# A change to a kernel

A Trainium2 kernel in raw Bass. Each change is traced through the code before it is run; then its result is given, and at the end why.

## The inputs

From the reference program:

~~~python
D_MODEL = 1024
BATCH = 1
SEQ = 1024
DEPTH = 1
DEC_BATCH = 8
DEC_SEQ = 8
PAST_LEN = 4096
PAGE_SIZE = 128
ATT_HEADS = 8
N_KV_HEADS = 2
HEAD_DIM = 64
ATT_WIDTH = ATT_HEADS * HEAD_DIM
ROPE_THETA = 500000.0
IDX_HEADS = 8
IDX_DIM = 64
TOPK_MAX = 256
Q_BLOCK = 128
GDN_HEADS = 4
GDN_DK = 128
GDN_DV = 128
GDN_WIDTH = GDN_HEADS * GDN_DV
GDN_CONV_DIM = 2 * GDN_HEADS * GDN_DK + GDN_WIDTH
CONV_K = 4
GDN_CHUNK = 64
MIX_WIDTH = ATT_WIDTH + GDN_WIDTH
D_FF = 2816
LN_EPS = 1e-5
NORM_EPS = 1e-6
DEEP_ALPHA = (2 * DEPTH) ** 0.25
DEEP_BETA = (8 * DEPTH) ** -0.25
SPLITS = (ATT_WIDTH, N_KV_HEADS * HEAD_DIM, N_KV_HEADS * HEAD_DIM, IDX_HEADS * IDX_DIM, IDX_DIM, IDX_HEADS,
          GDN_CONV_DIM, GDN_WIDTH, GDN_HEADS, GDN_HEADS)
IN_WIDTH = sum(SPLITS)
SPLIT_POINTS = tuple(int(s) for s in np.cumsum(SPLITS)[:-1])
kernel_name = 'dsa_gdn_macaron_deepnorm_step'
~~~

The reference program's inputs, by name, type and shape:

~~~text
x_prompt: float32 [1, 1024, 1024]
x_sample: float32 [8, 8, 1024]
cache_k: float32 [1, 320, 128, 2, 64]
cache_v: float32 [1, 320, 128, 2, 64]
cache_kidx: float32 [1, 320, 128, 64]
state_gdn: float32 [1, 8, 4, 128, 128]
state_conv: float32 [1, 8, 3, 1536]
page_table: int32 [8, 32]
ffn1_w_gate: float32 [1, 1024, 2816]
ffn1_w_up: float32 [1, 1024, 2816]
ffn1_w_down: float32 [1, 2816, 1024]
ln1_g: float32 [1, 1024]
ln1_b: float32 [1, 1024]
w_in: float32 [1, 1024, 3408]
conv_w: float32 [1, 4, 1536]
a_log: float32 [1, 4]
dt_bias: float32 [1, 4]
gdn_norm_w: float32 [1, 128]
w_o: float32 [1, 1024, 1024]
ln2_g: float32 [1, 1024]
ln2_b: float32 [1, 1024]
ffn2_w_gate: float32 [1, 1024, 2816]
ffn2_w_up: float32 [1, 1024, 2816]
ffn2_w_down: float32 [1, 2816, 1024]
ln3_g: float32 [1, 1024]
ln3_b: float32 [1, 1024]
~~~

## The kernel

This version passes the check below. Parts that the changes do not touch are left out, as marked.

~~~python
from contextlib import ExitStack
import numpy as np
import concourse.bass as bass
from concourse import mybir
F32 = mybir.dt.float32
F32R = mybir.dt.float32r
BF16 = mybir.dt.bfloat16
I32 = mybir.dt.int32
ALU = mybir.AluOpType
ACT = mybir.ActivationFunctionType
AX = mybir.AxisListType
P = 128
D = 1024
KT = D // P
PROMPT = 1024
DEC_B, DEC_T = 8, 8
SAMPLE = DEC_B * DEC_T
NT = PROMPT + SAMPLE
SLICES = 3
SL = 364
USED = (SL, SL, NT - 2 * SL)
TP = SLICES * SL
TILES = 9
# ... lines 24 to 27 left out
LN_EPS = 1e-5
NORM_EPS = 1e-6
def tile_width(t):
    return P if t < PROMPT // P else SAMPLE
def slices(t):
    return [slice(s * SL, (s + 1) * SL) for s in range(t)]
class Scope:
    def __init__(self, nc, ctx, name, side="left"):
        self.nc, self.ctx, self.name, self.side = nc, ctx, name, side
    def sb(self, name, shape, dt=F32):
        return self.ctx.enter_context(self.nc.sbuf_tensor(f"{self.name}_{name}", shape, dt, side=self.side))
    def ps(self, name, shape, dt=F32):
        return self.ctx.enter_context(self.nc.psum_tensor(f"{self.name}_{name}", shape, dt))
    def sem(self, name):
        return self.nc.alloc_semaphore(f"{self.name}_{name}")
class Named(dict):
    def __init__(self, sc):
        super().__init__()
        self.sc = sc
    def __missing__(self, name):
        self[name] = self.sc.sem(name)
        return self[name]
def three_pass(pe, out, w_hi, w_lo, x_hi, x_lo, ks, start=True, stop=True):
    last = None
    for n, k in enumerate(ks):
        for p, (w, x) in enumerate(((w_hi, x_hi), (w_hi, x_lo), (w_lo, x_hi))):
            for s in range(SLICES):
                last = pe.matmul(out[:, s, 0:USED[s]], w(k), x(k)[:, s * SL:s * SL + USED[s]],
                                 start=start and n == 0 and p == 0, stop=stop and n == len(ks) - 1 and p == 2)
    return last
def load_tokens(nc, x_prompt, x_sample, ident, res, x_hi, x_lo, raws, w_gate, w_up):
    with ExitStack() as ctx:
        sc = Scope(nc, ctx, "load")
        rows = sc.sb("rows", [P, 2, D])
        turned = sc.ps("turned", [P, 2, KT, P])
        rows_in = [sc.sem("rows_in0"), sc.sem("rows_in1")]
        turned_done, hi_done, lo_done, res_done, pads = (sc.sem(n) for n in (
            "turned_done", "hi_done", "lo_done", "res_done", "pads"))
        block = ctx.enter_context(nc.Block())
        @block.sync
        def _(sp):
            for t in range(TILES):
                w = tile_width(t)
                src = x_prompt[0, t * P:(t + 1) * P, :] if t < TILES - 1 else x_sample.rearrange("b t d -> (b t) d")
                if t >= 2:
                    sp.wait_ge(turned_done, t - 1)
                sp.dma_start(rows[0:w, t % 2, :], src).then_inc(rows_in[t % 2], 16)
        @block.gpsimd
        def _(pool):
            load_first(pool, raws, w_gate, w_up, sc.sem("first_in"))
# ... lines 78 to 90 left out
        def _(act):
            for t in range(TILES):
                w, c = tile_width(t), t * P
                act.wait_ge(turned_done, t + 1)
                act.activation(x_hi[:, :, c:c + w], turned[:, t % 2, :, 0:w], ACT.Copy).then_inc(hi_done, 1)
        @block.vector
        def _(dve):
            for buf in (x_hi, x_lo, res):
                dve.memset(buf[:, :, NT:TP].bitcast(F32) if buf is not res else buf[:, :, NT:TP], 0.0)
            for t in range(TILES):
                w, c = tile_width(t), t * P
                dve.wait_ge(hi_done, t + 1)
                dve.tensor_scalar(res[:, :, c:c + w], turned[:, t % 2, :, 0:w], ALPHA, None,
                                  ALU.mult).then_inc(res_done, 1)
                dve.tensor_tensor(x_lo[:, :, c:c + w], turned[:, t % 2, :, 0:w],
                                  x_hi[:, :, c:c + w].bitcast(F32), ALU.subtract).then_inc(lo_done, 1)
def first_weights(sc, name):
    return {k: sc.sb(f"{name}_raw_{k}", [P, 1024]) for k in "gu"}
def load_first(eng, raws, w_gate, w_up, sem):
    for kind, w in (("g", w_gate), ("u", w_up)):
# ... lines 111 to 116 stand in the diff
    return sum((u in POOL_SHIFTS) == own for u in range(t))
def halves_before(t, half, own):
    g = t // 3 * 3
# ... lines 120 to 126 stand in the diff
        row_mean = sc.sb("row_mean", [P, 2])
        eps, table = sc.sb("eps", [P, 1]), sc.sb("table", [P, 1])
        var = sc.sb("var", [P, TILES])
        raw = dict(raws, d=sc.sb("raw_d", [P, 1024]))
        res_scaled, pads_set = sc.sem("res_scaled"), sc.sem("pads_set")
        hi = {k: sc.sb(f"hi_{k}", [P, 1024], F32R) for k in "gu"}
        lo = {k: sc.sb(f"lo_{k}", [P, 1024], F32R) for k in "gu"}
        d_hi = sc.sb("hi_d", [P, 2, 1024], F32R)
        d_lo = sc.sb("lo_d", [P, 2, 1024], F32R)
        act_buf = sc.sb("hidden", [P, 2, TP])
        h_hi = sc.sb("h_hi", [P, 2, 2, TP], F32R)
        h_lo = sc.sb("h_lo", [P, 2, 2, TP], F32R)
        ps_a = sc.ps("ps_a", [P, SLICES, 512])
        ps_b = sc.ps("ps_b", [P, SLICES, 512])
# ... lines 141 to 146 stand in the diff
            own_rows = sc.sb("y_rows", [P, 2, D])
            y_rows = [own_rows[:, 0, :], own_rows[:, 1, :], raw["d"][:, :], raw["g"][:, :], raw["u"][:, :],
                      act_buf[:, 0, 0:D], act_buf[:, 1, 0:D], total[:, 0:D]]
            y_rows.append(y_rows[1])
        raw_in = {k: sc.sem(f"raw_in_{k}") for k in "gud"}
        whi_done = {k: sc.sem(f"whi_done_{k}") for k in "gud"}
        wlo_done = {k: sc.sem(f"wlo_done_{k}") for k in "gud"}
        gate_filled, up_filled, down_filled = (sc.sem(n) for n in ("gate_filled", "up_filled", "down_filled"))
        silu_done, mul_done, hhi_done, hlo_done, added_a, added_b = (sc.sem(n) for n in (
            "silu_done", "mul_done", "hhi_done", "hlo_done", "added_a", "added_b"))
        filled = {"g": gate_filled, "u": up_filled}
        block = ctx.enter_context(nc.Block())
        def weight_block(w, n):
            return w[0, :, bass.ts(n, P)].rearrange("(k p) f -> p k f", p=P)
        def load(eng, kind, n, first):
            if not first:
                eng.wait_ge(wlo_done[kind], n)
            if kind == "d":
                src = w_down[0, bass.ts(n, P), :]
                dst = raw["d"][:, :]
            else:
                src = weight_block(w_gate if kind == "g" else w_up, n)
                dst = raw[kind][:, :].rearrange("p (k f) -> p k f", k=KT)
            eng.dma_start(dst, src).then_inc(raw_in[kind], 16)
        @block.sync
        def _(sp):
# ... lines 173 to 175 left out
            for k, kind in enumerate("gu"):
                sp.wait_ge(wlo_done[kind], FB)
                sp.dma_start(raw[kind][:, :], w_down[0, bass.ts(FB - 2 + k, P), :]).then_inc(raw_in[kind], 16)
            if store is not None:
                column_load(sp, g_col[:, :], g_vec, s["shift_in"])
                sp.dma_start(b_row[:, :], b_vec.partition_broadcast(P)[:, 0, :]).then_inc(s["shift_in"], 16)
                for t in STORE_ORDER:
# ... lines 183 to 187 left out
                    dst = y_prompt[0, t * P:(t + 1) * P, :] if t < TILES - 1 else y_sample.rearrange("b t d -> (b t) d")
                    sp.dma_start(dst, y_rows[t][0:w, :]).then_inc(s["first_out" if t == 1 else "rows_out"], 16)
                sp.wait_ge(s["first_out"], 16)
                sp.wait_ge(s["rows_out"], 16 * (TILES - 1))
        @block.gpsimd
        def _(pool):
# ... lines 194 to 199 stand in the diff
                    pool.wait_ge(s["rows_act"], 2 * n + 2)
                    pool.tensor_tensor(y_rows[t], y_rows[t], b_row[:, :], ALU.add).then_inc(s["shifted"], 1)
        @block.tensor
        def _(pe):
            def gates(g, par, first=False):
                for fb in range(2):
# ... lines 206 to 211 left out
                    three_pass(pe, ps_a, lambda k: hi["g"][:, k * P:(k + 1) * P],
                               lambda k: lo["g"][:, k * P:(k + 1) * P],
                               lambda k: x_hi[:, k], lambda k: x_lo[:, k], range(KT)).then_inc(gate_filled, 1)
# ... lines 215 to 224 left out
            def residual_means(parts):
                for i in parts:
                    if i == 0:
                        pe.wait_ge(s["residual_summed"], KT - 1)
                    if i == 2:
                        pe.wait_ge(s["centred"], 1)
                    pe.matmul(stat[:, i % 2, 0:SL], ones_mean[:, :], total[:, cols[i]], start=True, stop=True
                              ).then_inc(s["mean_done"], 1)
            def turn(group, half):
# ... lines 234 to 425 left out
        def _(dve):
# ... lines 427 to 444 left out
            def centre(i):
                dve.wait_ge(s["mean_done"], i + 1)
                dve.tensor_tensor(res[:, :, cols[i]], res[:, :, cols[i]],
                                  stat[:, i % 2, 0:SL].unsqueeze(1).to_broadcast([P, KT, SL]),
                                  ALU.subtract).then_inc(s["centred"], 1)
            def sum_squares(m):
                dve.wait_ge(s["squared"], m + 1)
                if m >= 2:
                    dve.wait_ge(s["squares_summed"], m - 1)
                dve.tensor_tensor(total[:, :], total[:, :], act_buf[:, m % 2, :], ALU.add
                                  ).then_inc(s["squares_summed"], 1)
            def invert():
                dve.wait_ge(s["var_done"], 1)
                dve.tensor_copy(var[:, :], stat[:, 1, 0:TILES]).then_inc(s["var_copied"], 1)
# ... lines 459 to 537 left out
            for ps in (ps_a, ps_b):
                dve.memset(ps[:, SLICES - 1, USED[-1]:SL], 0.0).then_inc(pads_set, 1)
            weight_lo("g", 0)
            weight_lo("u", 0)
            dve.memset(eps[:, :], LN_EPS).then_inc(s["eps_set"], 1)
            for k in range(1, KT):
                if weigh:
                    dve.wait_ge(res_scaled, k + 1)
                if k >= 2:
                    dve.wait_ge(s["residual_summed"], k - 1)
                dve.tensor_tensor(total[:, :], res[:, 0, :] if k == 1 else total[:, :], res[:, k, :], ALU.add
                                  ).then_inc(s["residual_summed"], 1)
            per_chunk(dve, gates, down, lambda: down_lo(0))
# ... lines 551 to 727 stand in the diff
        s = Named(sc)
        block = ctx.enter_context(nc.Block())
        @block.sync
# ... lines 731 to 741 stand in the diff
                act.wait_ge(s["scaled"], k + 1)
                act.activation(x_hi[:, k, :], res[:, k, :], ACT.Identity, bias=gb[:, 1, k:k + 1]
                               ).then_inc(s["hi_done"], 1)
                act.activation(res[:, k, :], res[:, k, :], ACT.Identity, bias=gb[:, 1, k:k + 1]
                               ).then_inc(s["made"], 1)
        @block.vector
        def _(dve):
            def scale(k):
                dve.scalar_tensor_tensor(res[:, k, :], res[:, k, :], gb[:, 0, k:k + 1], rstd[:, :],
                                         ALU.mult, ALU.mult).then_inc(s["scaled"], 1)
            def low(k):
                dve.wait_ge(s["hi_done"], k + 1)
                dve.wait_ge(s["made"], k + 1)
                dve.tensor_tensor(x_lo[:, k, :], res[:, k, :], x_hi[:, k, :].bitcast(F32), ALU.subtract)
            dve.wait_ge(s["gb_in"], 32)
            scale(0)
            for k in range(1, KT):
                scale(k)
                low(k - 1)
            low(KT - 1)
HD = 64
# ... lines 763 to 765 left out
QKV_BLOCKS = 12
W_Q, W_K, W_V, W_QI, W_KI, W_WI, W_QKV, W_Z, W_BA = 0, 512, 640, 768, 1280, 1344, 1352, 2888, 3400
ROT = HD // 4
# ... lines 769 to 777 left out
def rope_tables():
    half = ROT // 2
# ... lines 780 to 788 left out
def index_work():
# ... lines 790 to 792 left out
    for c, pair in enumerate(pairs):
        for h in range(0, 8, 2):
            for part, head in ((0, h), (1, h + 1), (0, h + 1), (1, h)):
                t, lo, hi = pair[part]
                work.append((2 * c + part, t, head, lo, hi))
    return work
INDEX_FROM, INDEX_TO = 7, 12
# ... lines 800 to 808 left out
        first = (n - INDEX_FROM) * 16 + 2 * k
# ... lines 810 to 823 left out
    before = {}
# ... lines 825 to 829 left out
        sc = Scope(nc, ctx, "proj")
        raw = sc.sb("raw", [P, 2, 1024])
        w_hi = sc.sb("w_hi", [P, 2, 1024], F32R)
        w_lo = sc.sb("w_lo", [P, 2, 1024], F32R)
# ... lines 834 to 845 left out
        sq = sc.sb("sq", [P, 2, NT])
# ... lines 847 to 850 left out
        ps = [sc.ps("ps_a", [P, SLICES, 512]), sc.ps("ps_b", [P, SLICES, 512])]
# ... lines 852 to 857 left out
        rows = shared[0:27, TILES * P + TP:TILES * P + TP + QKV_BLOCKS * P]
# ... lines 859 to 862 left out
        block = ctx.enter_context(nc.Block())
        arrived, total, vec_blocks = [], [0, 0], [0]
        for n, (kind, _, parts) in enumerate(plan):
# ... lines 866 to 1056 left out
            def square(j):
                act.wait_ge(s["silu_done"], j + 1)
                if j >= 2:
                    act.wait_ge(s["spare_made"], before[("sum", j - 2)] + 1)
                act.activation(sq[:, j % 2, :], stage[:, j % 2, 0:NT], ACT.Square).then_inc(s["squared"], 1)
# ... lines 1062 to 1291 left out
        sc = Scope(nc, ctx, "delta")
# ... lines 1293 to 1305 left out
        block = ctx.enter_context(nc.Block())
        @block.sync
        def _(sp):
            for c in range(n_chunks):
                if c >= 2:
                    sp.wait_ge(s["turned"], c - 1)
                sp.dma_start(cur[:, c % 2], qkv_in[:, :, c * P:(c + 1) * P]).then_inc(s[f"staged{c % 2}"], 16)
            sp.wait_ge(s["state_done"], n_chunks)
            sp.dma_start(state_out, state[:, :, :]).then_inc(s["state_stored"], 16)
            sp.wait_ge(s["state_stored"], 16)
# ... lines 1316 to 1694 left out
    cols = slice(PROMPT, NT)
    upper, strict, causal_t, levels = masks
    with ExitStack() as ctx:
        sc = Scope(nc, ctx, "sdelta")
# ... lines 1699 to 1720 left out
        block = ctx.enter_context(nc.Block())
        state_rows = state[:, :, :, :].rearrange("p b h v -> p (b h) v")
        @block.sync
        def _(sp):
            sp.dma_start(cur[:, :, :], qkv_in[:, :, cols]).then_inc(s["staged"], 16)
            sp.dma_start(state_rows, state_in.rearrange("b h k v -> k (b h) v")).then_inc(s["state_loaded"], 16)
            sp.wait_ge(s["o_done"], 1)
            sp.dma_start(o_out, o[:, :, :].rearrange("p h v -> p (h v)")).then_inc(s["stored"], 16)
            for h in range(GH):
                sp.wait_ge(s["state_added"], h + 1)
                sp.dma_start(state_out[:, h].rearrange("b k v -> k b v"), state[:, :, h, :]).then_inc(s["stored"], 16)
            sp.wait_ge(s["stored"], 16 * (GH + 1))
        @block.gpsimd
        def _(pool):
            for dst, src in later_tables:
                pool.dma_start(dst, src).then_inc(s["later_in"], 16)
# ... lines 1737 to 1855 left out
                dve.tensor_tensor(dst[:, :, :], src[0:n], over_cols(scale, P), ALU.mult).then_inc(s["scaled"], 1)
# ... lines 1857 to 1931 left out
    _, numbers = nc.values_load_multi_w_load_instructions(pages[0:1, slot:slot + 4], engines=(engine,))
# ... lines 1933 to 1943 left out
        sc = Scope(nc, ctx, "ixs")
        raw = sc.sb("raw", [P, bufs, 4, P])
# ... lines 1946 to 1955 left out
        turned = sc.ps("turned", [P, 2, 512])
        dots = sc.ps("dots", [P, 2, 512])
        total = sc.ps("total", [P, 2, 512])
# ... lines 1959 to 1962 left out
        block = ctx.enter_context(nc.Block())
# ... lines 1964 to 1972 left out
        def _(sp):
            for n in range(total_steps):
                load_step(sp, mybir.EngineType.SP, "sp", n)
        @block.gpsimd
        def _(pool):
            for n in range(total_steps):
                load_step(pool, mybir.EngineType.Pool, "pool", n)
# ... lines 1980 to 2106 left out
    cols = []
    for _, w, total, eng in items:
        a = eng == "act"
        cols.append([w - TOPK + 1, 2 * TOPK - 1 - w, 2 if a else 1, -total if a else 0])
    table = np.broadcast_to(np.array(cols, np.float32).T[None], (P, 4, len(cols)))
# ... lines 2112 to 2121 left out
        self.table, self.bits = sc.sb(f"{name}_table", [P, 4, n]), sc.sb(f"{name}_bits", [P, TOP_BITS + n], I32)
        self.found, self.cand, self.hit, self.low, self.high = (
            sc.sb(f"{name}_{i}", [P, n], I32) for i in ("found", "cand", "hit", "low", "high"))
# ... lines 2125 to 2127 left out
        t, w, _, _ = self.items[i]
# ... lines 2129 to 2176 left out
        found, low, high, hit = (x[:, :] for x in (self.found, self.low, self.high, self.hit))
# ... lines 2178 to 2217 left out
        self.parts = sc.sb(f"{name}_parts", [P, 2 * ACT_PARTS])
# ... lines 2219 to 2252 left out
    for k, (n, a, _) in enumerate(slots):
# ... lines 2254 to 2259 left out
        sc = Scope(nc, ctx, "att")
        probs = sc.sb("probs", [P, 2, 2, PROMPT])
        probs_t = sc.sb("probs_t", [P, 2, 2, 8, P])
        peak, low = sc.sb("peak", [P, 4]), sc.sb("low", [P, 4])
# ... lines 2264 to 2272 left out
        turned = sc.ps("turned", [P, 2, 4, P])
# ... lines 2274 to 2276 left out
        block = ctx.enter_context(nc.Block())
# ... lines 2278 to 2280 left out
        def _(sp):
            for i, t in enumerate(order + [TILES - 1]):
                cols = slice(t * P, t * P + tile_width(t))
                sp.dma_start(q[:, :, cols], q_in[:, :, cols].rearrange("j p c -> p j c")).then_inc(s[f"q_in{i}"], 16)
            sp.wait_ge(s[f"q_in{TILES - 1}"], 16)
# ... lines 2286 to 2512 left out
def attend_sample(nc, ident, cache_k, cache_v, q_in, k_t, v_tok, sel_bf, pages, bias_s, mix_hi, mix_lo):
    pairs, chunks, bufs, lag = DEC_B // 2, PAGES // 4, 4, 10
    total = pairs * chunks
    owner = {0: ("sp", "sp", "act", "sp"), 1: ("act", "pool", "pool", "pool")}
    with ExitStack() as ctx:
        sc = Scope(nc, ctx, "ats")
# ... lines 2519 to 2529 left out
        low = sc.sb("low", [P, 2])
        sums = sc.sb("sums", [P, 2, chunks + 1])
        norm = sc.sb("norm", [P, 2])
        out = sc.sb("out", [P, 2, HD])
        turned = sc.ps("turned", [P, 2, 512])
# ... lines 2535 to 2540 left out
        block = ctx.enter_context(nc.Block())
# ... lines 2542 to 2577 left out
        def _(sp):
            for j in range(4):
                sp.dma_start(q[:, j, :], q_in[j, :, PROMPT:NT]).then_inc(s["q_in"], 16)
            load_all(sp, mybir.EngineType.SP, "sp")
        @block.gpsimd
        def _(pool):
            load_all(pool, mybir.EngineType.Pool, "pool")
# ... lines 2585 to 2729 left out
        def _(dve):
# ... lines 2731 to 2774 left out
            def scale(p):
# ... lines 2776 to 2784 left out
                for b2 in range(2):
                    for kv in range(2):
                        rows = slice(b2 * HD + kv * 32, b2 * HD + kv * 32 + 32)
                        ins = dve.tensor_scalar(out[rows, :, :],
# ... lines 2789 to 2791 left out
            def lo(p):
                dve.wait_ge(s["hi_done"], p + 1)
                for e in range(2):
                    ins = dve.tensor_tensor(mix_view(mix_lo, half(e), p), out_view(half(e), e),
                                            mix_view(mix_hi, half(e), p).bitcast(F32), ALU.subtract)
                ins.then_inc(s["lo_done"], 1)
            for it in range(total + lag + 4):
# ... lines 2799 to 2801 left out
                if p >= 1 and c == 0:
                    scale(p - 1)
                if 0 <= it - lag < total:
                    copy_probs(it - lag)
                if 0 <= it - 1 < total:
                    read_tops(it - 1)
# ... lines 2808 to 2820 stand in the diff
        def _(sp):
# ... lines 2822 to 2833 stand in the diff
            for par in range(2):
                pool.wait_ge(s[f"raw_in{par}"], 48)
            for m in range(KT):
# ... lines 2837 to 2855 stand in the diff
                act.wait_ge(s["res_in"], 16 * KT)
# ... lines 2857 to 2869 stand in the diff
                dve.memset(bank[:, SLICES - 1, USED[-1]:SL], 0.0).then_inc(s["pads_set"], 1)
# ... lines 2871 to 2889 stand in the diff
    t = {"ident": np.eye(P, dtype=np.float32), "ones": np.ones((P, P), np.float32),
         "ones_mean": np.full((P, P), 1.0 / D, np.float32)}
    t["cos"], t["sin"] = rope_tables()
# ... lines 2893 to 2908 left out
        sc = Scope(nc, ctx, name)
        s = Named(sc)
        block = ctx.enter_context(nc.Block())
        @block.sync
        def _(sp):
            for dst, src in pairs:
                sp.dma_start(dst, src).then_inc(s["in"], 16)
            sp.wait_ge(s["in"], 16 * len(pairs))
        @block.vector
        def _(dve):
            for buf in zeros:
                dve.memset(buf[:, :, :], 0.0)
            dve.wait_ge(s["in"], 16 * len(pairs))
            for dst, src in casts:
                dve.tensor_copy(dst, src)
def decoder_step(nc, a, t, out):
    def dram(name, shape):
        return nc.dram_tensor(name, shape, F32).ap()
    q_d, z_d = (dram(n, [4, P, NT]) for n in ("scratch_q", "scratch_z"))
    res_d = dram("scratch_res", [KT, P, TP])
    qkv_d = dram("scratch_qkv", [P, QKV_BLOCKS, NT])
    o_d = dram("scratch_o", [TILES, P, GH * P])
    items_p, items_s = top_items()
# ... lines 2932 to 2937 stand in the diff
        with ExitStack() as keep:
            with ExitStack() as c1:
                m = Scope(nc, c1, "first")
                x_hi = m.sb("x_hi", [P, KT, TP], F32R)
                x_lo = m.sb("x_lo", [P, KT, TP], F32R)
                with ExitStack() as c2:
                    res = Scope(nc, c2, "first").sb("res", [P, KT, TP])
                    raws = first_weights(Scope(nc, c2, "first"), "ffn1")
                    rstd = Scope(nc, c2, "first").sb("rstd", [P, TP])
                    rstd_tok = Scope(nc, c2, "first").sb("rstd_tok", [P, TILES])
                    with nc.cleanup_on_exit():
                        load_tokens(nc, a["x_prompt"], a["x_sample"], ident, res, x_hi, x_lo, raws,
# ... lines 2950 to 2956 stand in the diff
                k_t, ki_t = r.sb("k_t", [P, TP]), r.sb("ki_t", [P, TP])
                v_tok = r.sb("v_tok", [P, TILES, P])
                wi_tok = r.sb("wi_tok", [P, TILES, 8])
# ... lines 2960 to 2976 left out
            with ExitStack() as c2:
# ... lines 2978 to 2982 left out
                squares = b.sb("squares", [P, TILES, GH])
                with ExitStack() as c3:
# ... lines 2985 to 3025 left out
                    mix_hi = m.sb("mix_hi", [P, KT, TP], F32R)
                    mix_lo = m.sb("mix_lo", [P, KT, TP], F32R)
                    q = Scope(nc, c3, "att").sb("q", [P, 4, NT])
                    with nc.cleanup_on_exit():
                        attend_prompt(nc, ident[:, :], ident_bf[:, :], later_bf[:, :], q, k_t, v_tok, top_s,
                                      bias_p, bias_s, mix_hi, mix_lo, a["gdn_norm_w"], q_d, z_d, o_d, squares)
                with nc.cleanup_on_exit():
                    attend_sample(nc, ident[:, :], a["cache_k"].rearrange("l n p k d -> l n p (k d)"),
                                  a["cache_v"].rearrange("l n p k d -> l n p (k d)"), q_d, k_t, v_tok, sel_bf, pages,
                                  bias_s, mix_hi, mix_lo)
        with ExitStack() as c2:
# ... lines 3037 to 3047 stand in the diff
                    store=(a["ln3_g"][0], a["ln3_b"], out["y_prompt"], out["y_sample"]))
_INS = ["x_prompt", "x_sample", "cache_k", "cache_v", "cache_kidx", "state_gdn", "state_conv", "page_table",
        "ffn1_w_gate", "ffn1_w_up", "ffn1_w_down", "ln1_g", "ln1_b", "w_in", "conv_w", "a_log", "dt_bias",
        "gdn_norm_w", "w_o", "ln2_g", "ln2_b", "ffn2_w_gate", "ffn2_w_up", "ffn2_w_down", "ln3_g", "ln3_b"]
_OUTS = {"y_prompt": (1, 1024, 1024), "y_sample": (8, 8, 1024), "k_prompt": (1, 1, 1024, 2, 64),
# ... lines 3053 to 3068 left out
~~~

## The check

Each version is built for the chip and then run in the instruction-level simulator with its race detector on. The run must end, and the outputs must be finite and agree with the reference within bounds. A version can fail by a data race, a semaphore race, a deadlock, NaN or inf, wrong values, a read of memory that it has not written, or a refusal by the build. The simulator fills memory that was never written with NaN and refuses most reads of bytes that still belong to an earlier tile.

## Change 1, to the kernel above

~~~diff
--- before.py
+++ after.py
@@ -111,6 +111,10 @@
         eng.dma_start(raws[kind][:, :].rearrange("p (k f) -> p k f", k=KT),
                       w[0, :, 0:P].rearrange("(k p) f -> p k f", p=P)).then_inc(sem, 16)
     eng.wait_ge(sem, 32)
+def mixed_rows(k):
+    if k >= 4:
+        return [(slice(0, P), slice(k * P, (k + 1) * P))]
+    return [(slice(a * 64, a * 64 + 64), slice(a * 256 + k * 64, a * 256 + k * 64 + 64)) for a in range(2)]
 POOL_SHIFTS = (0, 3)
 STORE_ORDER = (1, 2, 0, 4, 5, 3, 6, 7, 8)
 def rows_before(t, own):
@@ -120,7 +124,7 @@
     group = [u for u in range(g, g + 3) if (u in POOL_SHIFTS) == own]
     return 2 * rows_before(g, own) + half * len(group) + group.index(t)
 def ffn(nc, name, w_gate, w_up, w_down, res, x_hi, x_lo, raws, ident, ones_mean, rstd_tok, rstd=None, weigh=False,
-        store=None):
+        store=None, row_means=None):
     with ExitStack() as ctx:
         sc = Scope(nc, ctx, name)
         total = sc.sb("total", [P, TP])
@@ -141,6 +145,9 @@
         stat = sc.ps("stat", [P, 2, 512])
         cols = slices(SLICES)
         s = Named(sc)
+        if row_means is not None:
+            w_rows, w_means = row_means
+            row_buf = sc.sb("row_buf", [P, D])
         if store is not None:
             g_vec, b_vec, y_prompt, y_sample = store
             g_col, b_row = sc.sb("g_col", [P, KT]), sc.sb("b_row", [P, D])
@@ -194,6 +201,23 @@
             load(pool, "d", 0, True)
             with pool.Fori(1, FB - 2) as n:
                 load(pool, "d", n, False)
+            if row_means is not None:
+                for k in range(KT):
+                    if k >= 1:
+                        pool.wait_ge(s["rows_meant"], k)
+                    parts = mixed_rows(k)
+                    for dst, src in parts:
+                        pool.dma_start(row_buf[dst, :], w_rows[0, src, :]).then_inc(s["rows_loaded"], 16)
+                    pool.wait_ge(s["rows_loaded"], 16 * sum(len(mixed_rows(j)) for j in range(k + 1)))
+                    width = D // 2
+                    while width >= 1:
+                        out = row_buf[:, 0:width] if width > 1 else w_means[:, k:k + 1]
+                        ins = pool.tensor_tensor(out, row_buf[:, 0:width], row_buf[:, width:2 * width], ALU.add)
+                        ins.then_inc(s["rows_folded"], 1)
+                        pool.wait_ge(s["rows_folded"], k * 10 + 11 - width.bit_length())
+                        width //= 2
+                    pool.tensor_scalar(w_means[:, k:k + 1], w_means[:, k:k + 1], 1.0 / D, None, ALU.mult
+                                       ).then_inc(s["rows_meant"], 1)
             if store is not None:
                 pool.wait_ge(s["shift_in"], 32)
                 for n, t in enumerate(POOL_SHIFTS):
@@ -551,177 +575,7 @@
 def column_load(eng, dst, vec, sem):
     with eng.bass.allow_non_contiguous_dma(reason="a kilobyte or so of scales"):
         eng.dma_start(dst, vec.rearrange("(k p) -> p k", p=P)).then_inc(sem, 16)
-def norm(nc, name, g, b, ident, ones_mean, res, x_hi, x_lo, resid_out=None, early=None, store=None):
-    with ExitStack() as ctx:
-        sc = Scope(nc, ctx, name)
-        gb = sc.sb("gb", [P, 2, KT])
-        sq = sc.sb("sq", [P, 2, KT, SL])
-        eps = sc.sb("eps", [P, 1])
-        table = sc.sb("table", [P, 1])
-        rstd = sc.sb("rstd", [P, SLICES, SL])
-        mean = sc.ps("mean", [P, SLICES, 512])
-        var = sc.ps("var", [P, 2, 512])
-        if store is not None:
-            turned = sc.ps("turned", [P, 3, 4, P])
-            rows = sc.sb("rows", [P, 3, D])
-        s = Named(sc)
-        block = ctx.enter_context(nc.Block())
-        cols = slices(SLICES)
-        last_slice = [((t + 1) * P - 1 if t < TILES - 1 else NT - 1) // SL for t in range(TILES)]
-        @block.sync
-        def _(sp):
-            column_load(sp, gb[:, 0, :], g[0], s["gb_in"])
-            column_load(sp, gb[:, 1, :], b[0], s["gb_in"])
-            if resid_out is not None:
-                for i in range(SLICES):
-                    for h in range(2):
-                        sp.wait_ge(s["made"], KT * i + 4 * h + 4)
-                        sp.dma_start(resid_out[4 * h:4 * h + 4, :, cols[i]].rearrange("k p c -> p k c"),
-                                     res[:, 4 * h:4 * h + 4, cols[i]]).then_inc(s["res_out"], 16)
-                sp.wait_ge(s["res_out"], 32 * SLICES)
-            if early is not None:
-                early(sp, s["early_in"])
-            if store is not None:
-                y_prompt, y_sample = store
-                for t in range(TILES):
-                    w = tile_width(t)
-                    dst = (y_prompt[0, t * P:(t + 1) * P, :] if t < TILES - 1
-                           else y_sample.rearrange("b t d -> (b t) d"))
-                    sp.wait_ge(s["copied"], 2 * t + 2)
-                    sp.dma_start(dst, rows[0:w, t % 3, :]).then_inc(s[f"out_done{t % 3}"], 16)
-                for r in range(3):
-                    sp.wait_ge(s[f"out_done{r}"], 16 * ((TILES - r + 2) // 3))
-        @block.tensor
-        def _(pe):
-            def means(i):
-                for k in range(KT):
-                    last = pe.matmul(mean[:, i, 0:SL], ones_mean[:, :], res[:, k, cols[i]],
-                                     start=k == 0, stop=k == KT - 1)
-                last.then_inc(s["mean_done"], 1)
-            def variances(i):
-                pe.wait_ge(s["squared"], i + 1)
-                if i >= 2:
-                    pe.wait_ge(s["std_done"], i - 1)
-                for k in range(KT):
-                    last = pe.matmul(var[:, i % 2, 0:SL], ones_mean[:, :], sq[:, i % 2, k, :],
-                                     start=k == 0, stop=k == KT - 1)
-                last.then_inc(s["var_done"], 1)
-            def turn(i):
-                for t in range(TILES):
-                    if last_slice[t] != i:
-                        continue
-                    w = tile_width(t)
-                    pe.wait_ge(s["made"], KT * (i + 1))
-                    for half in range(2):
-                        n = 2 * t + half
-                        if n >= 3:
-                            pe.wait_ge(s["copied"], n - 2)
-                        for k in range(4):
-                            last = pe.transpose(turned[0:w, n % 3, k, :], res[:, half * 4 + k, t * P:t * P + w],
-                                                ident[:, :])
-                        last.then_inc(s["turned_done"], 1)
-            means(0)
-            means(1)
-            variances(0)
-            means(2)
-            variances(1)
-            variances(2)
-            if store is not None:
-                for i in range(SLICES):
-                    turn(i)
-        @block.scalar
-        def _(act):
-            def square(i):
-                act.wait_ge(s["centred"], i + 1)
-                if i >= 2:
-                    act.wait_ge(s["var_done"], i - 1)
-                act.activation(sq[:, i % 2, :, :], res[:, :, cols[i]], ACT.Square).then_inc(s["squared"], 1)
-            def root(i):
-                act.wait_ge(s["var_done"], i + 1)
-                act.activation(rstd[:, i, :], var[:, i % 2, 0:SL], ACT.Sqrt, bias=eps[:, :]
-                               ).then_inc(s["std_done"], 1)
-            def shift(i, h):
-                act.wait_ge(s["squared"], i + 1)
-                act.wait_ge(s["scaled"], 2 * i + h + 1)
-                for k in range(4 * h, 4 * h + 4):
-                    act.activation(res[:, k, cols[i]], res[:, k, cols[i]], ACT.Identity, scale=gb[:, 0, k:k + 1],
-                                   bias=gb[:, 1, k:k + 1]).then_inc(s["made"], 1)
-                if x_hi is not None:
-                    act.wait_ge(s["made"], KT * i + 4 * h + 4)
-                    act.activation(x_hi[:, 4 * h:4 * h + 4, cols[i]], res[:, 4 * h:4 * h + 4, cols[i]], ACT.Copy
-                                   ).then_inc(s["hi_done"], 1)
-            act.wait_ge(s["eps_set"], 1)
-            act.activation(table[:, :], eps[:, :], ACT.Sqrt)
-            square(0)
-            square(1)
-            root(0)
-            act.wait_ge(s["gb_in"], 32)
-            shift(0, 0)
-            shift(0, 1)
-            square(2)
-            root(1)
-            shift(1, 0)
-            root(2)
-            shift(1, 1)
-            shift(2, 0)
-            shift(2, 1)
-        @block.vector
-        def _(dve):
-            def centre(i):
-                dve.wait_ge(s["mean_done"], i + 1)
-                dve.tensor_tensor(res[:, :, cols[i]], res[:, :, cols[i]],
-                                  mean[:, i, 0:SL].unsqueeze(1).to_broadcast([P, KT, SL]),
-                                  ALU.subtract).then_inc(s["centred"], 1)
-            def invert(i):
-                dve.wait_ge(s["std_done"], i + 1)
-                dve.reciprocal(rstd[:, i, :], rstd[:, i, :]).then_inc(s["inverted"], 1)
-            def scale(i):
-                dve.wait_ge(s["inverted"], i + 1)
-                dve.wait_ge(s["squared"], i + 1)
-                dve.wait_ge(s["centred"], i + 1)
-                for h in range(2):
-                    r = res[:, 4 * h:4 * h + 4, cols[i]]
-                    dve.tensor_tensor(r, r, rstd[:, i, :].unsqueeze(1).to_broadcast([P, 4, SL]), ALU.mult
-                                      ).then_inc(s["scaled"], 1)
-            def low(i, h):
-                if x_hi is not None:
-                    dve.wait_ge(s["hi_done"], 2 * i + h + 1)
-                    dve.wait_ge(s["made"], KT * i + 4 * h + 4)
-                    x = slice(4 * h, 4 * h + 4)
-                    dve.tensor_tensor(x_lo[:, x, cols[i]], res[:, x, cols[i]], x_hi[:, x, cols[i]].bitcast(F32),
-                                      ALU.subtract)
-            def copy(i):
-                for t in range(TILES):
-                    if store is None or last_slice[t] != i:
-                        continue
-                    w = tile_width(t)
-                    for half in range(2):
-                        n = 2 * t + half
-                        dve.wait_ge(s["turned_done"], n + 1)
-                        if t >= 3:
-                            dve.wait_ge(s[f"out_done{t % 3}"], 16 * (t // 3))
-                        dve.tensor_copy(rows[0:w, t % 3, half * 512:half * 512 + 512].rearrange(
-                            "p (k f) -> p k f", k=4), turned[0:w, n % 3, :, :]).then_inc(s["copied"], 1)
-            dve.memset(eps[:, :], LN_EPS).then_inc(s["eps_set"], 1)
-            centre(0)
-            centre(1)
-            invert(0)
-            scale(0)
-            centre(2)
-            low(0, 0)
-            low(0, 1)
-            invert(1)
-            scale(1)
-            copy(0)
-            low(1, 0)
-            invert(2)
-            scale(2)
-            low(1, 1)
-            copy(1)
-            low(2, 0)
-            low(2, 1)
-            copy(2)
-def apply_norm(nc, name, g, b, rstd, res, x_hi, x_lo, resid_out):
+def apply_norm(nc, name, g, b, rstd, res, x_hi, x_lo, resid_out=None, early=None):
     with ExitStack() as ctx:
         sc = Scope(nc, ctx, name)
         gb = sc.sb("gb", [P, 2, KT])
@@ -731,11 +585,14 @@
         def _(sp):
             column_load(sp, gb[:, 0, :], g[0], s["gb_in"])
             column_load(sp, gb[:, 1, :], b[0], s["gb_in"])
-            for k in range(0, KT, 2):
-                sp.wait_ge(s["made"], k + 2)
-                sp.dma_start(resid_out[k:k + 2].rearrange("k p c -> p k c"), res[:, k:k + 2, :]
-                             ).then_inc(s["res_out"], 16)
-            sp.wait_ge(s["res_out"], 16 * KT // 2)
+            if early is not None:
+                early(sp, s["early_in"])
+            if resid_out is not None:
+                for k in range(0, KT, 2):
+                    sp.wait_ge(s["made"], k + 2)
+                    sp.dma_start(resid_out[k:k + 2].rearrange("k p c -> p k c"), res[:, k:k + 2, :]
+                                 ).then_inc(s["res_out"], 16)
+                sp.wait_ge(s["res_out"], 16 * KT // 2)
         @block.scalar
         def _(act):
             for k in range(KT):
@@ -2808,13 +2665,17 @@
                 p, c = divmod(it - lag - 3, chunks)
                 if p >= 1 and c == 0:
                     lo(p - 1)
-def mixer_output(nc, w_o, res_in, mix_hi, mix_lo, res):
+def mixer_output(nc, w_o, w_means, ident, ones_mean, res_in, mix_hi, mix_lo, res, rstd_tok, rstd):
     with ExitStack() as ctx:
         sc = Scope(nc, ctx, "wo")
         raw = sc.sb("raw", [P, 2, 1024])
         w_hi = sc.sb("w_hi", [P, 2, 1024], F32R)
         w_lo = sc.sb("w_lo", [P, 2, 1024], F32R)
+        total, sq = sc.sb("total", [P, TP]), sc.sb("sq", [P, 2, TP])
+        eps, table, var = sc.sb("eps", [P, 1]), sc.sb("table", [P, 1]), sc.sb("var", [P, TILES])
         ps = [sc.ps("ps_a", [P, SLICES, 512]), sc.ps("ps_b", [P, SLICES, 512])]
+        stat = sc.ps("stat", [P, 2, 512])
+        cols = slices(SLICES)
         s = Named(sc)
         block = ctx.enter_context(nc.Block())
         @block.sync
@@ -2822,12 +2683,12 @@
             for m in range(KT):
                 if m >= 2:
                     sp.wait_ge(s["lo_made"], m - 1)
-                dst, cols = raw[:, m % 2, :].rearrange("p (k f) -> p k f", k=KT), slice(m * P, (m + 1) * P)
+                dst, part = raw[:, m % 2, :].rearrange("p (k f) -> p k f", k=KT), slice(m * P, (m + 1) * P)
                 for a in range(2):
                     sp.dma_start(dst[a * HD:(a + 1) * HD, 0:4, :],
-                                 w_o[0, a * 4 * HD:(a + 1) * 4 * HD, cols].rearrange("(k p) f -> p k f", p=HD)
+                                 w_o[0, a * 4 * HD:(a + 1) * 4 * HD, part].rearrange("(k p) f -> p k f", p=HD)
                                  ).then_inc(s[f"raw_in{m % 2}"], 16)
-                sp.dma_start(dst[:, 4:KT, :], w_o[0, 8 * HD:, cols].rearrange("(k p) f -> p k f", p=P)
+                sp.dma_start(dst[:, 4:KT, :], w_o[0, 8 * HD:, part].rearrange("(k p) f -> p k f", p=P)
                              ).then_inc(s[f"raw_in{m % 2}"], 16)
         @block.gpsimd
         def _(pool):
@@ -2837,19 +2698,60 @@
                 pool.dma_start(res[:, m, :], res_in[m]).then_inc(s["res_in"], 16)
         @block.tensor
         def _(pe):
+            def block_of(m):
+                pe.wait_ge(s["lo_made"], m + 1)
+                if m >= 2:
+                    pe.wait_ge(s["added"], m - 1)
+                hi = lambda k: w_hi[:, m % 2, k * P:(k + 1) * P]
+                lo = lambda k: w_lo[:, m % 2, k * P:(k + 1) * P]
+                if m < KT - 1:
+                    three_pass(pe, ps[m % 2], hi, lo, lambda k: mix_hi[:, k], lambda k: mix_lo[:, k], range(KT)
+                               ).then_inc(s["filled"], 1)
+                    return
+                for i in range(SLICES):
+                    c = slice(i * SL, i * SL + USED[i])
+                    for k in range(KT):
+                        for p, (w, x) in enumerate(((hi, mix_hi), (hi, mix_lo), (lo, mix_hi))):
+                            last = pe.matmul(ps[1][:, i, 0:USED[i]], w(k), x[:, k, c],
+                                             start=k == 0 and p == 0, stop=k == KT - 1 and p == 2)
+                    last.then_inc(s["slice_filled"], 1)
+            def residual_means(parts):
+                for i in parts:
+                    if i == 0:
+                        pe.wait_ge(s["residual_summed"], KT - 1)
+                    if i == 2:
+                        pe.wait_ge(s["centred"], 1)
+                    pe.matmul(stat[:, i % 2, 0:SL], ones_mean[:, :], total[:, cols[i]], start=True, stop=True
+                              ).then_inc(s["mean_done"], 1)
+            def variances():
+                for part, squares in ((0, total), (1, sq[:, 1])):
+                    if part == 0:
+                        pe.wait_ge(s["stat_cleared"], 1)
+                        pe.wait_ge(s["squares_summed"], KT - 2)
+                    else:
+                        pe.wait_ge(s["last_squared"], SLICES)
+                    for t in range(TILES):
+                        w = tile_width(t)
+                        last = pe.matmul(stat[0:w, part, t:t + 1],
+                                         squares[:, t * P:t * P + w], ones_mean[:, 0:1], start=True, stop=True)
+                    last.then_inc(s["var_done"], 1)
+                pe.wait_ge(s["inverted"], 1)
+                pe.wait_ge(s["added"], KT - 1)
+                flat = ps[0][:, :, :].rearrange("p s c -> p (s c)")
+                for t in range(TILES):
+                    w = tile_width(t)
+                    last = pe.transpose(flat[:, t * P:t * P + w], rstd_tok[0:w, t:t + 1].to_broadcast([w, P]),
+                                        ident[0:w, 0:w])
+                last.then_inc(s["spread"], 1)
             pe.wait_ge(s["mix_padded"], 1)
             pe.wait_ge(s["pads_set"], 2)
-            def pair(i, first=False):
-                for par in range(2):
-                    pe.wait_ge(s["lo_made"], i * 2 + par + 1)
-                    if not first:
-                        pe.wait_ge(s["added"], i * 2 + par - 1)
-                    three_pass(pe, ps[par], lambda k: w_hi[:, par, k * P:(k + 1) * P],
-                               lambda k: w_lo[:, par, k * P:(k + 1) * P], lambda k: mix_hi[:, k],
-                               lambda k: mix_lo[:, k], range(KT)).then_inc(s["filled"], 1)
-            pair(0, first=True)
-            with pe.Fori(1, KT // 2) as i:
-                pair(i)
+            for m in range(KT):
+                block_of(m)
+                if m == 1:
+                    residual_means((0, 1))
+                if m == 2:
+                    residual_means((2,))
+            variances()
         @block.scalar
         def _(act):
             def scale_residual():
@@ -2857,13 +2759,35 @@
                 for k in range(KT):
                     act.activation(res[:, k, :], res[:, k, :], ACT.Copy, scale=ALPHA
                                    ).then_inc(s["res_scaled"], 1)
+            def square(m):
+                act.wait_ge(s["centred"], SLICES)
+                act.wait_ge(s["added"], m + 1)
+                if m >= 3:
+                    act.wait_ge(s["squares_summed"], m - 2)
+                act.activation(total[:, :] if m == 0 else sq[:, m % 2, :], res[:, m, :], ACT.Square
+                               ).then_inc(s["squared"], 1)
             for m in range(KT):
                 if m == 2:
                     scale_residual()
+                if m >= 4:
+                    square(m - 4)
+                act.wait_ge(s["rows_centred"], m + 1)
                 act.wait_ge(s[f"raw_in{m % 2}"], 48 * (m // 2 + 1))
                 if m >= 2:
                     act.wait_ge(s["filled"], m - 1)
                 act.activation(w_hi[:, m % 2, :], raw[:, m % 2, :], ACT.Copy).then_inc(s["hi_made"], 1)
+            for m in range(KT - 4, KT - 1):
+                square(m)
+            act.wait_ge(s["eps_set"], 1)
+            act.wait_ge(s["squares_summed"], KT - 3)
+            for i in range(SLICES):
+                act.wait_ge(s["slice_added"], i + 1)
+                act.activation(sq[:, 1, cols[i]], res[:, KT - 1, cols[i]], ACT.Square).then_inc(s["last_squared"], 1)
+            act.activation(table[:, :], eps[:, :], ACT.Sqrt)
+            act.wait_ge(s["var_added"], 1)
+            act.activation(var[:, :], var[:, :], ACT.Sqrt, bias=eps[:, :]).then_inc(s["rooted"], 1)
+            act.wait_ge(s["spread"], 1)
+            act.activation(rstd[:, 512:NT], ps[0][:, :, :].rearrange("p s c -> p (s c)")[:, 512:NT], ACT.Copy)
         @block.vector
         def _(dve):
             for bank in ps:
@@ -2871,19 +2795,78 @@
             for mix in (mix_hi, mix_lo):
                 ins = dve.memset(mix[:, :, NT:TP].bitcast(F32), 0.0)
             ins.then_inc(s["mix_padded"], 1)
+            dve.memset(eps[:, :], LN_EPS).then_inc(s["eps_set"], 1)
+            def centre_rows(m):
+                dve.wait_ge(s[f"raw_in{m % 2}"], 48 * (m // 2 + 1))
+                r = raw[:, m % 2, :].rearrange("p (k f) -> p k f", k=KT)
+                dve.tensor_tensor(r, r, w_means[:, :].unsqueeze(2).to_broadcast([P, KT, P]), ALU.subtract
+                                  ).then_inc(s["rows_centred"], 1)
             def low(m):
                 dve.wait_ge(s["hi_made"], m + 1)
+                dve.wait_ge(s["rows_centred"], m + 1)
                 dve.tensor_tensor(w_lo[:, m % 2, :], raw[:, m % 2, :], w_hi[:, m % 2, :].bitcast(F32),
                                   ALU.subtract).then_inc(s["lo_made"], 1)
+            def centre(i):
+                dve.wait_ge(s["mean_done"], i + 1)
+                dve.tensor_tensor(res[:, :, cols[i]], res[:, :, cols[i]],
+                                  stat[:, i % 2, 0:SL].unsqueeze(1).to_broadcast([P, KT, SL]),
+                                  ALU.subtract).then_inc(s["centred"], 1)
+            def sum_squares(m):
+                dve.wait_ge(s["squared"], m + 1)
+                if m >= 2:
+                    dve.wait_ge(s["squares_summed"], m - 1)
+                dve.tensor_tensor(total[:, :], total[:, :], sq[:, m % 2, :], ALU.add
+                                  ).then_inc(s["squares_summed"], 1)
+            centre_rows(0)
+            centre_rows(1)
             low(0)
             low(1)
-            dve.wait_ge(s["res_scaled"], KT)
+            for k in range(1, KT):
+                dve.wait_ge(s["res_scaled"], k + 1)
+                if k >= 2:
+                    dve.wait_ge(s["residual_summed"], k - 1)
+                dve.tensor_tensor(total[:, :], res[:, 0, :] if k == 1 else total[:, :], res[:, k, :], ALU.add
+                                  ).then_inc(s["residual_summed"], 1)
             for m in range(KT):
+                r = res[:, m, :].rearrange("p (s c) -> p s c", s=SLICES)
+                if m == KT - 1:
+                    sum_squares(m - 2)
+                    dve.wait_ge(s["mean_done"], SLICES)
+                    dve.memset(stat[:, :, 0:TILES], 0.0).then_inc(s["stat_cleared"], 1)
+                    for i in range(SLICES):
+                        dve.wait_ge(s["slice_filled"], i + 1)
+                        dve.tensor_tensor(r[:, i, :], r[:, i, :], ps[1][:, i, 0:SL], ALU.add
+                                          ).then_inc(s["slice_added"], 1)
+                    continue
                 dve.wait_ge(s["filled"], m + 1)
-                r = res[:, m, :].rearrange("p (s c) -> p s c", s=SLICES)
+                if m == 2:
+                    dve.wait_ge(s["centred"], 2)
                 dve.tensor_tensor(r, r, ps[m % 2][:, :, 0:SL], ALU.add).then_inc(s["added"], 1)
                 if m + 2 < KT:
+                    centre_rows(m + 2)
                     low(m + 2)
+                if m == 1:
+                    dve.wait_ge(s["added"], 2)
+                    centre(0)
+                    centre(1)
+                if m == 2:
+                    dve.wait_ge(s["added"], 3)
+                    centre(2)
+                    dve.wait_ge(s["centred"], SLICES)
+                if m >= 5:
+                    sum_squares(m - 4)
+            sum_squares(KT - 4)
+            sum_squares(KT - 2)
+            dve.wait_ge(s["var_done"], 1)
+            dve.tensor_copy(var[:, :], stat[:, 0, 0:TILES]).then_inc(s["var_copied"], 1)
+            dve.wait_ge(s["var_copied"], 1)
+            dve.wait_ge(s["var_done"], 2)
+            dve.tensor_tensor(var[:, :], var[:, :], stat[:, 1, 0:TILES], ALU.add).then_inc(s["var_added"], 1)
+            dve.wait_ge(s["rooted"], 1)
+            dve.reciprocal(rstd_tok[:, :], var[:, :]).then_inc(s["inverted"], 1)
+            dve.memset(rstd[:, NT:TP], 0.0)
+            dve.wait_ge(s["spread"], 1)
+            dve.tensor_copy(rstd[:, 0:512], ps[0][:, 0, :])
 def shape_tables():
     i = np.arange(P)
     later = i[None, :] > i[:, None]
@@ -2932,6 +2915,7 @@
     with ExitStack() as ctx:
         sc = Scope(nc, ctx, "main")
         ident, ones, ones_mean = (sc.sb(n, [P, P]) for n in ("ident", "ones", "ones_mean"))
+        wo_means = sc.sb("wo_means", [P, KT])
         with nc.cleanup_on_exit():
             load_constants(nc, "tables", [(ident[:, :], t["ident"]), (ones[:, :], t["ones"]),
                                           (ones_mean[:, :], t["ones_mean"])])
@@ -2950,7 +2934,7 @@
                                     a["ffn1_w_gate"], a["ffn1_w_up"])
                     with nc.cleanup_on_exit():
                         ffn(nc, "ffn1", a["ffn1_w_gate"], a["ffn1_w_up"], a["ffn1_w_down"], res, x_hi, x_lo,
-                            raws, ident, ones_mean, rstd_tok, rstd=rstd)
+                            raws, ident, ones_mean, rstd_tok, rstd=rstd, row_means=(a["w_o"], wo_means))
                     with nc.cleanup_on_exit():
                         apply_norm(nc, "ln1", a["ln1_g"], a["ln1_b"], rstd, res, x_hi, x_lo, res_d)
                 r = Scope(nc, keep, "main", side="right")
@@ -3037,11 +3021,14 @@
             res = Scope(nc, c2, "second").sb("res", [P, KT, TP])
             raws = first_weights(Scope(nc, c2, "second"), "ffn2")
             rstd_tok = Scope(nc, c2, "second").sb("rstd_tok", [P, TILES])
+            spread = ExitStack()
+            rstd = Scope(nc, spread, "second").sb("rstd", [P, TP])
             with nc.cleanup_on_exit():
-                mixer_output(nc, a["w_o"], res_d, mix_hi, mix_lo, res)
+                mixer_output(nc, a["w_o"], wo_means, ident, ones_mean, res_d, mix_hi, mix_lo, res, rstd_tok, rstd)
             with nc.cleanup_on_exit():
-                norm(nc, "ln2", a["ln2_g"], a["ln2_b"], ident, ones_mean, res, mix_hi, mix_lo,
-                     early=lambda eng, sem: load_first(eng, raws, a["ffn2_w_gate"], a["ffn2_w_up"], sem))
+                apply_norm(nc, "ln2", a["ln2_g"], a["ln2_b"], rstd, res, mix_hi, mix_lo,
+                           early=lambda eng, sem: load_first(eng, raws, a["ffn2_w_gate"], a["ffn2_w_up"], sem))
+            spread.close()
             with nc.cleanup_on_exit():
                 ffn(nc, "ffn2", a["ffn2_w_gate"], a["ffn2_w_up"], a["ffn2_w_down"], res, mix_hi, mix_lo,
                     raws, ident, ones_mean, rstd_tok, weigh=True,
~~~

### Trace

1. The hunks, in order.
- `mixed_rows(k)`: a row map of `w_o`; for k < 4 two 64-partition pieces, otherwise one of 128.
- `ffn` signature: `row_means`.
- `ffn` buffers: `row_buf` [P, 1024] F32, 4096 bytes.
- `ffn` gpsimd: loads, folds and scaling into `w_means`; semaphores `rows_loaded`, `rows_folded`, `rows_meant`.
- `norm` removed; `apply_norm` gets an optional `resid_out` and `early`.
- `mixer_output` buffers: `total`, `sq`, `eps`, `table`, `var`, and PSUM `stat` (2 banks).
- `mixer_output` sync: `cols` renamed `part`.
- Tensor: unrolled blocks, last block by slices, residual means, variances, spread.
- Scalar: squares, a `rows_centred` wait, last squares, root, half of `rstd`.
- Vector: `centre_rows`, residual sum, `centre`, `sum_squares`, final statistics.
- `decoder_step`: `wo_means`, the new arguments, `rstd` in its own stack `spread`.

2. Row map. For k = 1, a = 1, partitions 64..127 take rows 320..383. The mixer loads `w_o[0, a * 4 * HD:...]` by `"(k p) f -> p k f", p=HD`, so partition 64+p of k = 1 is row 256+64+p. The same. For k >= 4, rows k*128 match `w_o[0, 8 * HD:...]`. Closed.

3. Pool folding. Does each fold read finished bytes? For k = 0, two DMAs give 32 and the wait is 32; at k = 3 it is 128; at k = 7 it is 16*(8+4) = 192. Width 512 has bit length 10, so the wait is k*10 + 1; width 1 gives k*10 + 10, after exactly ten folds. The scaling reads `w_means` after that wait. The next DMA waits `rows_meant` >= k, so all reads of `row_buf` are over. The Trainium skill warns that consecutive Pool instructions are not ordered across cores; every fold is followed by a wait. Operands are SBUF only, legal for GpSimd. Closed.

4. Space in ffn1, bytes per partition: constants 1536 + `wo_means` 32; `x_hi`, `x_lo` 69888; `res` 34944; raws 8192; `rstd` 4368; `rstd_tok` 36; `total` 4368; small ones 52; `raw_d` 4096; `hi`/`lo` of g and u 16384; `d_hi`, `d_lo` 16384; `hidden` 8736; `h_hi`, `h_lo` 34944; `row_buf` 4096. The sum is 208056. The Trainium skill's SBUF page gives about 208 KiB usable, 212992. It fits, with small rounding. In ffn2 `row_buf` is absent and `spread.close()` frees `rstd`; there `g_col`, `b_row` and the row buffers add 12320, for about 211912, only 32 more than before. It fits too.

5. PSUM in the mixer: `ps_a` 3 banks, `ps_b` 3, `stat` 2, eight in all. Exactly the limit.

6. Start of the mixer. Vector runs `centre_rows(0)`, `centre_rows(1)` after `raw_in0`, `raw_in1` reach 48; `rows_centred` = 2. Scalar waits `rows_centred` >= 1, then 2, and makes hi(0), hi(1); `hi_made` = 2. Vector `low(0)`, `low(1)`; `lo_made` = 2. Scalar at m = 2 runs `scale_residual()`, and `res_scaled` reaches 8. Vector sums k = 1..7 into `total`; `residual_summed` = 7. Each add waits for the previous. Sync reloads raw for m = 2 after `lo_made` >= 1, that is after the last reader of slot 0. No race here.

7. Vector trip m = 0: waits `filled` >= 1. Tensor runs `block_of(0)` on `lo_made` 1, so it is met; `added` = 1. Then `centre_rows(2)` gives `rows_centred` 3 and `low(2)` waits `hi_made` >= 3. Scalar at m = 2 waits `rows_centred` 3, `raw_in0` 96 and `filled` 1; all come. `lo_made` = 3.

8. Vector trip m = 1: `filled` 2, `added` = 2, `centre_rows(3)`, `low(3)` needs `hi_made` 4. Scalar m = 3 has no square and needs `rows_centred` 4, `filled` 2; met. Then `centre(0)`, `centre(1)` wait `mean_done` 1 and 2. Tensor issues `residual_means((0, 1))` after `block_of(1)`, on `residual_summed` 7; met. `centred` = 2.

9. Vector trip m = 2. Tensor `block_of(2)` has `lo_made` 3 and `added` 1, so `filled` = 3. Vector waits `centred` >= 2, adds (`added` = 3), and then meets
`if m + 2 < KT: centre_rows(m + 2); low(m + 2)`. `centre_rows(4)` gets `raw_in0` 144 because sync needs `lo_made` 3; `rows_centred` = 5. `low(4)` does `dve.wait_ge(s["hi_made"], m + 1)`, that is 5.
Who makes `hi_made` 5? Scalar's trip m = 4, whose first act is `if m >= 4: square(m - 4)`, so `square(0)`, which begins `act.wait_ge(s["centred"], SLICES)`, that is 3.
Can `centred` be 3 by then? Its only increment is in `centre`, and the third call, `centre(2)`, stands in the `if m == 2:` branch, printed after the `if m + 2 < KT:` body. Vector reaches it only after `low(4)` passes its wait.

10. Can anything break that cycle? `s = Named(sc)` is made for this block alone, so the `centred` of ffn is another semaphore. The Scalar loop stands complete in the diff, and hi(4) comes after `square(0)` in its stream. Before that point Scalar has issued hi(0)..hi(3), so `hi_made` stops at 4. Tensor can finish `block_of(2)` and `residual_means((2,))` (`centred` >= 1 holds, `mean_done` = 3) and `block_of(3)`, then stops at `lo_made` >= 5. Neither it nor sync or Pool raises `hi_made` or `centred`. Vector waits for Scalar and Scalar for Vector, on every schedule.

11. The remaining places, briefly. `residual_means((2,))` rewrites `stat` bank 0 only after `centred` 1, so `centre(0)` has read it. `square(0)` overwrites `total` only after `centred` 3, which follows all the mean matmuls. The stat memset waits `mean_done` 3 and comes after Vector's wait for `centred` 3, which covers its own reads; the variance matmuls wait `stat_cleared`. The spread into `ps[0]` waits `added` 7, past block 6's read; Vector then reads bank 0 (columns 0..511) and Scalar columns 512 onward, in other banks. In `apply_norm`, `gb_in` reaches 32 and `early` ends with its own wait. None of these fails before the mixer, and ffn1 showed no fault in step 3.

12. Weighing. The one fault found is certain: after Vector's third add, `low(4)` needs hi(4), which sits behind `square(0)`, which needs `centre(2)`, which sits behind `low(4)`. No earlier race, refusal or space excess was found. The forecast is a hang in `mixer_output`.

Verdict before the run: it deadlocks (chance of passing: 3 in 100).

### Result

The version deadlocked.

~~~text
DeadlockException: Deadlock detected!
simulate(): machine quiescent with 5 timeline(s) still parked — deadlock:
  Core 0: DVE waits for ACT, ACT waits for DVE.
  The program has branches, so an instruction said to be still to come may never run.
  Core 0: DVE is stuck at I-21590 (EventSemaphore, just before kernel.py:2807): wo_hi_made (Sem119) is 4 and must be >= 5. ACT I-21480 (Activation, kernel.py:2778) would add 1, but comes 3 instructions after I-21475, where ACT is stuck; 3 more instructions would add to it.
  Core 0: ACT is stuck at I-21475 (EventSemaphore, just before kernel.py:2767): wo_centred (Sem110) is 2 and must be >= 3. DVE I-21594 (TensorTensor, kernel.py:2811) would add 1, but comes 3 instructions after I-21590, where DVE is stuck.
  Core 0: SP is stuck at I-20799 (DMACopy, kernel.py:2688): wo_lo_made (Sem102) is 4 and must be >= 5. DVE I-21591 (TensorTensor, kernel.py:2807) would add 1, but comes 1 instruction after I-21590, where DVE is stuck; 3 more instructions would add to it.
  Core 0: PE is stuck at I-21122 (EventSemaphore, just before kernel.py:55): wo_lo_made (Sem102) is 4 and must be >= 5. DVE I-21591 (TensorTensor, kernel.py:2807) would add 1, but comes 1 instruction after I-21590, where DVE is stuck; 3 more instructions would add to it.
  Core 0: PL is stuck at I-21665 (EventSemaphore, just before kernel.py:3026): barrier_Pool_Activation_PE_DVE_SP_gather (Sem96) is 0 and must be >= 4. ACT I-21656 (Drain, just after kernel.py:2790) would add 1, but comes 31 instructions after I-21475, where ACT is stuck; 23 more instructions would add to it.
~~~

## Trying a fix

Step 9 names the cycle: DVE parks with `wo_hi_made` 4 of 5, ACT with `wo_centred` 2 of 3. `centre(2)` must precede `low(4)`. Likewise `sum_squares(1)` must precede `low(7)`, since `square(3)` awaits it; the later sums must run 3, 4, 5, 6, but 3 is missing and 5 precedes 4.

~~~diff
--- before.py
+++ after.py
@@ -2831,5 +2831,5 @@
                 r = res[:, m, :].rearrange("p (s c) -> p s c", s=SLICES)
                 if m == KT - 1:
-                    sum_squares(m - 2)
+                    sum_squares(m - 4)
                     dve.wait_ge(s["mean_done"], SLICES)
                     dve.memset(stat[:, :, 0:TILES], 0.0).then_inc(s["stat_cleared"], 1)
@@ -2843,4 +2843,10 @@
                     dve.wait_ge(s["centred"], 2)
                 dve.tensor_tensor(r, r, ps[m % 2][:, :, 0:SL], ALU.add).then_inc(s["added"], 1)
+                if m == 2:
+                    dve.wait_ge(s["added"], 3)
+                    centre(2)
+                    dve.wait_ge(s["centred"], SLICES)
+                if m >= 5:
+                    sum_squares(m - 4)
                 if m + 2 < KT:
                     centre_rows(m + 2)
@@ -2850,12 +2856,6 @@
                     centre(0)
                     centre(1)
-                if m == 2:
-                    dve.wait_ge(s["added"], 3)
-                    centre(2)
-                    dve.wait_ge(s["centred"], SLICES)
-                if m >= 5:
-                    sum_squares(m - 4)
-            sum_squares(KT - 4)
-            sum_squares(KT - 2)
+            for k in range(KT - 4, KT - 1):
+                sum_squares(k)
             dve.wait_ge(s["var_done"], 1)
             dve.tensor_copy(var[:, :], stat[:, 0, 0:TILES]).then_inc(s["var_copied"], 1)
~~~

From the other engines `centre(2)` needs only `mean_done` 3, which Tensor supplies after block 2, so `square(0)` and hi(4) can follow. `sum_squares(1)` needs `squared` 2, already made on Scalar's trip 5, and frees `square(3)` before `low(7)`. The sums now run 1 to 6, meeting Scalar's wait for 5 and Tensor's for 6. No space changes. The remaining risk is a race or value fault in the final statistics or the second norm, which no run has reached yet. Chance of passing: 87 in 100.

The patched version passed the check.

The run confirms that the patched version passes the whole check; it was not run on a chip. The patch removes the hang that the messages report, the second hang behind `low(7)` and the fault in the order and number of the sums. It drops no part of the change. The two reorderings and the mended sums were not run alone.

## Why change 1 failed

The deciding rule comes from the code: each engine meets its waits in stream order, so no wait may need an increment that stands behind it through another engine. Before the change Scalar's loop held no squares. Hi(4) needed only its load and `filled`, so `low` could directly follow the add, and the statistics were made in `norm`, a later block.

The same rule gives a second hang, which no run showed alone: `square(3)`, ahead of hi(7), needs `squares_summed` 1, and `sum_squares(1)` stood behind `low(7)`.

A counted chain adds a rule of its own: a helper that waits for a count needs that many increments to come from calls that can run before it. The failing version calls `sum_squares` for 1, 2, 5, 4, 6. At 5 the wait is for `squares_summed` 4 and only 2 exist; and five calls could never give the six that `variances` awaits. The patched version calls 1 to 6 in order.

The same waits would hang a chip.

The trace in hindsight. The forecast of a hang in `mixer_output` was right, and steps 9 and 10 decided it; both hold. Steps 11 and 12 have a gap: the `sum_squares` calls were never traced against the trips of Scalar's loop or counted. So the place of `sum_squares(1)` behind `low(7)`, the missing call for 3 and the total of five instead of six went unseen. The first run stopped before the mixer's last statistics; the patched version ran through them and through `apply_norm` and passed.

To carry over. When squares or similar work are placed ahead of a producer in one engine's loop, list for each trip what the other engine must have issued before it, and compare with the order inside that engine's own trip. Do this for the later trips too, after the first cycle is found. Also list every call of a counted helper in stream order, with those in a trip that leaves by `continue` and those after the loop. Check that each call's wait is met by the calls before it, and that the total reaches what the other engines await.
